# A change to a kernel

A Trainium2 kernel in raw Bass. Each change is traced through the code before it is run; then its result is given, and at the end why.

## The inputs

From the reference program:

~~~python
D_MODEL = 1024
BATCH = 1
SEQ = 512
DEPTH = 1
SG_WIDTH = 512
SG_GROUPS = 8
SG_GROUP_DIM = SG_WIDTH // SG_GROUPS
CHUNK = 128
CV_WIDTH = 512
CV_KERNEL = 31
SB_HEADS = 8
SB_HEAD_DIM = 64
SB_WIDTH = SB_HEADS * SB_HEAD_DIM
Q_BLOCK = 128
N_BRANCH = 3
D_FF = 2816
FFN_KERNEL = 3
IN_COLS = 2 * SG_WIDTH + 2 * CV_WIDTH + 3 * SB_WIDTH + N_BRANCH * D_MODEL
EPS = 1e-6
D_RNN = 1024
N_RNN_BLOCKS = 8
RNN_BLOCK = D_RNN // N_RNN_BLOCKS
CONV_WIDTH = 4
LRU_C = 8.0
HEAD_DIM = 64
N_Q_HEADS = 16
N_KV_HEADS = 4
Q_PER_KV = N_Q_HEADS // N_KV_HEADS
D_ATTN = N_Q_HEADS * HEAD_DIM
D_KV = N_KV_HEADS * HEAD_DIM
WINDOW = 128
BLOCK = 128
ROPE_DIM = HEAD_DIM // 4
ROPE_THETA = 500000.0
NORM_EPS = 1e-6
OFF_RNN_X = 0
OFF_RNN_G = OFF_RNN_X + D_RNN
OFF_Q = OFF_RNN_G + D_RNN
OFF_K = OFF_Q + D_ATTN
OFF_V = OFF_K + D_KV
OFF_ATTN_G = OFF_V + D_KV
OFF_MERGE_R = OFF_ATTN_G + D_ATTN
OFF_MERGE_A = OFF_MERGE_R + D_MODEL
D_IN = OFF_MERGE_A + D_MODEL
_drawn_inputs = setup_inputs
def setup_inputs(seed=0):
    out = dict(first_inputs(seed))
    for name, value in second_inputs(seed + 1).items():
        if name != "x":
            out[name + "_2"] = value
    return out
def setup_inputs(seed=0):
    import zlib
    import numpy as np
    out = dict(_drawn_inputs(seed))
    spreads = {}
    factors = {'sg_ln_g': 4.952,
     'sg_ln_b': 4.713,
     'cv_ln_g': 2.93,
     'cv_ln_b': 3.515,
     'q_norm_g': 7.554,
     'k_norm_g': 7.9,
     'norm_g_2': 8.0,
     'conv_b_2': 5.558,
     'lru_b_a_2': 42.343,
     'lru_b_x_2': 35.286,
     'attn_sinks_2': 38.72,
     'final_norm_g_2': 8.086}
    for name, (base, spread) in spreads.items():
        noise = np.random.default_rng([zlib.crc32(name.encode()), seed]).standard_normal(out[name].shape)
        drawn = base * np.exp(spread * noise) if base else spread * noise
        out[name] = __import__('jax').numpy.asarray(drawn.astype(out[name].dtype))
    for name, factor in factors.items():
        out[name] = (out[name] * factor).astype(out[name].dtype)
    return out
~~~

## The kernel

This version passes the check below. Parts that the changes do not touch are left out, as marked.

~~~python
import math
from contextlib import ExitStack
import concourse.bass as bass
from concourse import mybir
F32 = mybir.dt.float32
F32R = mybir.dt.float32r
ALU = mybir.AluOpType
ACT = mybir.ActivationFunctionType
AX = mybir.AxisListType
P = 128
SEQ = 512
TT = SEQ // P
D = 1024
KD = D // P
# ... lines 15 to 19 left out
DH = 64
D_FF = 2816
NF = D_FF // P
# ... lines 23 to 26 left out
KVH = 4
# ... lines 28 to 36 left out
U_C = U_B + 12
U_D = U_C + 36
U_E = U_D + 8
U_F = U_E + 2 * NF
U_G = U_F + NF
U_GA = U_G + 12
U_GR = U_GA + 8
U_H = U_GR + 16
# ... lines 45 to 52 left out
DR_F = DR_E + 2 * NF
DR_G = DR_F + KD
DR_GA = DR_G + 12
DR_GR = DR_GA + 8
DR_H = DR_GR + 16
# ... lines 58 to 80 left out
S_ATT = 140
# ... lines 82 to 94 left out
def program(nc, x, ln1_g, w_in, b_gate, sg_ln_g, sg_ln_b, sg_w, sg_b, w_a_out, cv_w, cv_b, cv_ln_g,
# ... lines 96 to 100 left out
    def at(name, shape, dt, kb):
        size = 4 * math.prod(shape[1:])
        assert base + int(kb * 1024) + size <= 229344, name
        return nc.alloc_sbuf_tensor_at(name, shape, dt, offset=base + int(kb * 1024))
    with ExitStack() as ctx:
# ... lines 106 to 108 left out
        XH = at("XH", [P, KD, SEQ], F32R, 48)
        XL = at("XL", [P, KD, SEQ], F32R, 64)
# ... lines 111 to 117 left out
        RBC = at("RBC", [P, SEQ], F32, 86)
        SGB = at("SGB", [P, KW, P], F32, 88)
        SMALL = at("SMALL", [P, 256], F32, 90)
# ... lines 121 to 126 left out
        QK = at("QK", [P, 2, TT, W], F32, 96)
        MERG = at("MERG", [P, KD, SEQ], F32, 96)
        XCM = at("XCM", [P, KD, SEQ], F32, 112)
        QKT = at("QKT", [P, 2, KW, SEQ], F32, 112)
        VATT = at("VATT", [P, TT, W], F32, 128)
        VSG = at("VSG", [P, TT, W], F32, 136)
        TG1 = at("TG1", [P, SEQ], F32, 144)
        CPAD = at("CPAD", [P, KW, 544], F32, 146)
        CACC = at("CACC", [P, KW, SEQ], F32, 155)
        UU = at("UU", [P, KW, SEQ], F32, 163)
        ATT = at("ATT", [P, KW, SEQ], F32, 171)
# ... lines 138 to 148 left out
        TMPY = at("TMPY", [P, SEQ], F32, 203)
        X1 = at("X1", [P, KD, SEQ], F32, 112)
# ... lines 151 to 157 left out
        YA = at("YA", [P, KD, SEQ], F32, 96)
        Q2 = at("Q2", [P, TT, D], F32, 128)
        YR = at("YR", [P, KD, SEQ], F32, 128)
        KDUP = at("KDUP", [P, TT, KVH, 2 * DH], F32, 144)
        LRUW = at("LRUW", [P, 2 * KD, P], F32, 144)
# ... lines 163 to 186 stand in the diff
        XSCR = nc.dram_tensor("x_channel_major", [P, KD * SEQ], F32, kind="Internal").ap()
        def sem(name):
            return ctx.enter_context(nc.semaphore(name))
        landed = [sem("landed0"), sem("landed1")]
# ... lines 191 to 196 stand in the diff
        ss_clear = sem("ss_clear")
        hi_done, lo_done = sem("hi_done"), sem("lo_done")
        unit_done = sem("unit_done")
        drained = sem("drained")
# ... lines 201 to 226 left out
        rope_ready, rt_t, q2t_ready = sem("rope_ready"), sem("rt_t"), sem("q2t_ready")
        ya_silu = sem("ya_silu")
        uc_first, uc_ready, bd_done = sem("uc_first"), sem("uc_ready"), sem("bd_done")
        gate_ri, tanh_ready, a_exp, a_sq = sem("gate_ri"), sem("tanh_ready"), sem("a_exp"), sem("a_sq")
# ... lines 231 to 240 stand in the diff
        quad_done, down_done, out_done = sem("quad_done"), sem("down_done"), sem("out_done")
        x2t_t, x2t_ready, fin_sq, fin_ms, fin_sd, fin_ready = (
# ... lines 243 to 257 left out
        def rows(w, r0, nr, c0, ncol):
            return w[0, r0 * P:(r0 + nr) * P, c0:c0 + ncol].rearrange("(k p) c -> p k c", p=P)
        def transfers():
# ... lines 261 to 277 left out
            for half in range(2):
                yield rows(w_down, NF - 4, 4, half * 512, 512)
            for c0 in (IN2_Q, IN2_Q + 512, IN2_KV):
                for r0 in (0, 4):
                    yield rows(w_in_2, r0, 4, c0, 512)
            for m in range(4):
                yield rows(w_in_2, 0, 8, IN2_GA + m * 256, 256)
            for m in range(4):
# ... lines 286 to 294 stand in the diff
        block = ctx.enter_context(nc.Block())
        @block.sync
        def _(sp):
            xt = x.rearrange("o (t p) d -> p (o t) d", p=P)
            for t in range(TT):
                sp.dma_start(XTOK[:, t, :], xt[:, t, :]).then_inc(x_in[t], 16)
            for p, src in enumerate(transfers()):
# ... lines 302 to 318 left out
                if p == U_C // 2 + 6:
                    sp.wait_ge(xscr_out, 16)
                    sp.wait_ge(sc_done, HEADS)
                    sp.dma_start(X1[:].rearrange("p k s -> p (k s)"), XSCR).then_inc(xres_in, 16)
                if p == U_GR // 2 + 1:
                    sp.wait_ge(q2t_ready, KD + KVH)
                    sp.dma_start(LRUW[:, 0:KD, :], lru_w_a_2[0].rearrange("n c d -> c n d"))\
# ... lines 326 to 331 stand in the diff
            for t in range(TT):
                sp.wait_ge(fin_ready, t + 1)
                sp.dma_start(out.rearrange("o (t p) d -> p (o t) d", p=P)[:, t, :], XT2[:, t, :])\
                  .then_inc(stored, 16)
            sp.wait_ge(stored, 16 * TT)
        @block.gpsimd
        def _(pool):
# ... lines 339 to 373 left out
            pool.memset(AM[:, 1:3, :], 0.0).then_inc(gchain, 1)
            n += 2
            pool.wait_ge(gchain, n)
            pool.affine_select(out=AM[:, 1, :], in_=AM[:, 1, :], compare_op=ALU.is_gt, fill=-BIG,
                               base=0, pattern=[[1, P]], channel_multiplier=-1).then_inc(consts, 1)
            pool.affine_select(out=AM[:, 2, :], in_=AM[:, 2, :], compare_op=ALU.is_ge, fill=-BIG,
# ... lines 380 to 402 stand in the diff
                n, r = src.shape[0], c
                assert r // P == (r + n - 1) // P
                act.dma_start(ROWS[r % P:r % P + n, r // P, :], src).then_inc(vec_in, 16)
# ... lines 406 to 429 left out
            def link(ins):
                nonlocal ns
                ins.then_inc(schain, 1)
                ns += 1
                act.wait_ge(schain, ns)
            def hi(n, i=0):
                act.wait_ge(landed[n // 2 % 2], 16 * (n // 4 + 1) + 16 * i)
                if n >= 4:
                    act.wait_ge(unit_done, n - 3 + 4 * i)
                act.activation(ring(WH, n), staged(n), ACT.Copy).then_inc(hi_done, 1)
# ... lines 440 to 512 left out
            for b in range(3):
                if b == 0:
                    act.wait_ge(tg_used, 8)
                    act.wait_ge(av_done, HEADS)
                    src = UU
                elif b == 1:
                    act.wait_ge(att_read, HEADS)
                    src = ATT
# ... lines 521 to 622 left out
            for m in range(KD):
                hi(U_GA + m + 4)
                act.wait_ge(rt_t, m + 1 + max(0, m - 4))
                act.activation(Q2T[:, m, :], PS[:, 4 + m % 2, :], ACT.Copy).then_inc(q2t_ready, 1)
                if m >= 4:
                    act.wait_ge(rt_t, 2 * m - 2)
                    act.activation(K2T[:, m - 4, P:], PS[:, 6 + m % 2, :], ACT.Copy)\
# ... lines 630 to 638 stand in the diff
                        act.activation(buf[:, par, idx, :], buf[:, par, idx, :], ACT.Exp,
                                       bias=SMALL[:, c0 + 4 + j:c0 + 5 + j],
                                       accum_out=SMALL[:, c0 + 12 + j:c0 + 13 + j])\
# ... lines 642 to 651 stand in the diff
            def first_tap(c):
                act.wait_ge(drained, DR_GR + 4 * (c // 2) + c % 2 + 1)
                if c >= 2:
                    act.wait_ge(iu_ready, c - 1)
                    act.wait_ge(bsq_ready, c - 1)
                act.activation(UC[c % 2][:], UP2[:, c % 2, 4:516], ACT.Identity,
                               scale=col(V_CW2 + 3 * KD + c), bias=col(V_CB2 + c))\
                   .then_inc(uc_first, 1)
# ... lines 660 to 667 left out
            def rec_exp(c):
                act.wait_ge(gate_ri, 2 * c + 2)
                act.activation(YR[:, c, :], RR[c % 2][:], ACT.Exp,
                               scale=SMALL[:, S_NSP8 + c:S_NSP8 + c + 1]).then_inc(a_exp, 1)
                act.activation(RR[c % 2][:], RR[c % 2][:], ACT.Tanh,
                               scale=SMALL[:, S_SP8 + c:S_SP8 + c + 1]).then_inc(tanh_ready, 1)
            def rec_root(c):
# ... lines 675 to 738 stand in the diff
                               .rearrange("p b c -> p (b c)"), ACT.Copy).then_inc(x2t_ready, 1)
            for i in range(4):
                hi(U_O + i + 4)
# ... lines 742 to 754 left out
        def _(dve):
            nv = 0
            def link(ins):
                nonlocal nv
                ins.then_inc(vchain, 1)
                nv += 1
                dve.wait_ge(vchain, nv)
            def lo(n, i=0):
                dve.wait_ge(hi_done, n + 1 + 4 * i)
                dve.tensor_tensor(ring(WL, n), staged(n), ring(WH, n).bitcast(F32), ALU.subtract)\
                   .then_inc(lo_done, 1)
# ... lines 766 to 798 left out
            for n in range(U_A, U_B + 4):
# ... lines 800 to 805 left out
                if n >= 4:
                    if t == 0:
                        dve.wait_ge(unit_done, U_A + 4 * j + 4)
                    dst = (QK[:, 0, t, :], QK[:, 1, t, :], VSG[:, t, :], VATT[:, t, :])[j]
# ... lines 810 to 857 left out
            def taps(k):
                nonlocal taps_done
                for _ in range(k):
# ... lines 861 to 869 left out
                    else:
                        dve.wait_ge(c_tap, taps_done - 1)
                        ins = dve.scalar_tensor_tensor(
# ... lines 873 to 886 left out
            for i in range(12):
                dve.wait_ge(unit_done, U_B + i + 1)
                if i in (0, 1, 4, 5):
                    c = i % 4 + (2 if i >= 4 else 0)
                    dst = CPAD[:, c, 32:]
# ... lines 892 to 949 left out
            for b in range(3):
                for q in range(2):
                    for r in range(6):
# ... lines 953 to 997 left out
                        if b == 1 and q == 1 and r == 3:
                            for c in range(KW):
                                dve.wait_ge(c_sq, c + 1)
                                if c:
                                    dve.wait_ge(c_ssum, c)
                                    ins = dve.tensor_tensor(TG0[:], TG0[:], TG1[:], ALU.add)
# ... lines 1004 to 1132 left out
            for v, nh in ((Q2[:].rearrange("p t (h d) -> p t h d", d=DH), 16),
# ... lines 1134 to 1144 left out
                link(dve.tensor_tensor(r_[3], a, sin, ALU.mult))
                dve.tensor_tensor(a, r_[0], r_[1], ALU.subtract).then_inc(rope_ready, 1)
                dve.tensor_tensor(b2, r_[2], r_[3], ALU.add).then_inc(rope_ready, 1)
            dve.wait_ge(rope_ready, 4)
            dve.tensor_copy(KDUP[:, :, :, DH:], KDUP[:, :, :, 0:DH]).then_inc(rope_ready, 1)
            for m in range(KD):
# ... lines 1151 to 1191 stand in the diff
                    ins = dve.scalar_tensor_tensor(
                        UC[c % 2][:], UP2[:, c % 2, 1 + j:1 + j + SEQ], col(V_CW2 + KD * j + c),
                        UC[c % 2][:], ALU.mult, ALU.add)
                    if j:
                        link(ins)
                    else:
                        ins.then_inc(uc_ready, 1)
            def rec_square(c):
                dve.wait_ge(a_sq, c + 1)
                dve.wait_ge(tanh_ready, c + 1)
                dve.scalar_tensor_tensor(RR[c % 2][:], UC[c % 2][:], 1.0, RR[c % 2][:], ALU.add,
                                         ALU.mult).then_inc(bsq_ready, 1)
            def rec_scan(c):
                dve.wait_ge(bsqrt, c + 1)
                dve.wait_ge(iu_ready, c + 1)
# ... lines 1207 to 1295 stand in the diff
            for t in range(TT):
                dve.wait_ge(x2t_ready, t + 1)
                v = XT2[:, t, 0:512]
                dve.tensor_tensor(v, PS[:, t, :], v, ALU.add).then_inc(drained, 1)
# ... lines 1300 to 1313 left out
        def _(pe):
            def mm(out_, lhsT, rhs, start, stop):
                return pe.matmul(out_, lhsT, rhs, start=start, stop=stop, skip_group_check=True)
# ... lines 1317 to 1323 left out
            def cm_unit(n, bank, mh, ml, i=0, ready=None):
                unit(n, i)
                wh, wl = ring(WH, n), ring(WL, n)
                for k in range(KD):
                    if ready:
                        ready(k)
                    last = split_mm(PS[:, bank, :], wh[:, k, :], wl[:, k, :], mh[:, k, :], ml[:, k, :],
                                    k == 0, k == KD - 1)
                last.then_inc(unit_done, 1)
# ... lines 1333 to 1356 left out
            def x_parts(e):
                def ready(k):
                    pe.wait_ge(xh_ready, KD * e + k + 1)
                    pe.wait_ge(xl_ready, KD * e + k + 1)
# ... lines 1361 to 1368 left out
            def tr(out_, in_):
                return pe.transpose(out_, in_, IDENT[:])
# ... lines 1371 to 1397 left out
            for i in range(12):
# ... lines 1399 to 1417 left out
                if 0 <= h < HEADS:
                    pe.wait_ge(a_ready, h + 1)
                    rows_ = slice(DH * (h % 2), DH * (h % 2) + DH)
# ... lines 1421 to 1435 left out
                if 0 <= h < HEADS:
# ... lines 1437 to 1443 left out
                    rows_ = slice(DH * (h % 2), DH * (h % 2) + DH)
# ... lines 1445 to 1460 left out
            def branch(b, i, ln):
                n0 = U_C + 12 * b
# ... lines 1463 to 1506 left out
            for m in range(KD):
                pe.wait_ge(drained, DR_D - 7 + m if m < 4 else DR_D + m - 3)
                def ready(k):
                    pe.wait_ge(mh_ready, k + 1)
                    pe.wait_ge(ml_ready, k + 1)
# ... lines 1512 to 1544 left out
            for half in range(2):
                n0 = U_G - 4 + 2 * half
# ... lines 1547 to 1589 left out
            def block_diagonal(c):
                pe.wait_ge(uc_ready, c + 1)
                if c:
                    pe.wait_ge(gate_ri, 2 * c)
                else:
# ... lines 1595 to 1678 stand in the diff
                pe.wait_ge(m2l_ready, k + 1)
            x_tokens(0)
            x_tokens(1)
            for u in range(4):
                tm_unit(U_O + u, u, 0, M2H, M2L, m2_parts, lambda t: pe.wait_ge(drained, DR_O))
# ... lines 1684 to 1707 left out
    return np.concatenate([np.cos(ang), np.sin(ang)], axis=1).astype(np.float32)
def kernel(**inputs):
# ... lines 1710 to 1716 stand in the diff
            for name, a in arrays.items()]
    out = nc.dram_tensor("out", inputs["x"].shape, F32, kind="ExternalOutput").ap()
# ... lines 1719 to 1721 left out
~~~

## The check

Each version is built for the chip and then run in the instruction-level simulator with its race detector on. The run must end, and the outputs must be finite and agree with the reference within bounds. A version can fail by a data race, a semaphore race, a deadlock, NaN or inf, wrong values, a read of memory that it has not written, or a refusal by the build. The simulator fills memory that was never written with NaN and refuses most reads of bytes that still belong to an earlier tile.

## Change 1, to the kernel above

~~~diff
--- before.py
+++ after.py
@@ -163,24 +163,27 @@
         V2 = at("V2", [P, TT, 256], F32, 152)
         Q2T = at("Q2T", [P, KD, SEQ], F32, 156)
         K2T = at("K2T", [P, KVH, P + SEQ], F32, 172)
-        AM = at("AM", [P, 3, P], F32, 182)
-        S2 = [at("S2A", [P, 2, 2, 256], F32, 183.5), None]
-        PT = at("PT", [P, 2, 2, 2, P], F32, 187.5)
-        UP2 = at("UP2", [P, 2, 516], F32, 191.5)
-        RT = at("RT", [P, 4, SEQ], F32, 196)
-        S2[1] = at("S2B", [P, 2, 2, 256], F32, 195.625)
-        RR = [at(f"RR{i}", [P, SEQ], F32, 199.625 + 2 * i) for i in range(2)]
-        II = [at(f"II{i}", [P, SEQ], F32, 203.625 + 2 * i) for i in range(2)]
+        AM = at("AM", [P, 3, P], F32, 82.5)
+        S2 = [at("S2A", [P, 2, 2, 256], F32, 182), at("S2B", [P, 2, 2, 256], F32, 190)]
+        PT = at("PT", [P, 2, 2, 2, P], F32, 186)
+        UP2 = at("UP2", [P, 2, 516], F32, 194)
+        RT = at("RT", [P, 4, SEQ], F32, 199)
+        RR = [at(f"RR{i}", [P, SEQ], F32, 198.0625 + 2 * i) for i in range(2)]
+        II = [at(f"II{i}", [P, SEQ], F32, 202.0625 + 2 * i) for i in range(2)]
+        GT = at("GT", [P, 4, SEQ], F32, 206.0625)
+        GS2 = at("GS2", [P, 4, SEQ], F32, 214.0625)
         UC = [at("UC0", [P, SEQ], F32, 80.5), at("UC1", [P, SEQ], F32, 88)]
-        GT = at("GT", [P, 2, SEQ], F32, 91)
-        BH2 = at("BH2", [P, KD, SEQ], F32R, 156)
-        BL2 = at("BL2", [P, KD, SEQ], F32R, 172)
-        MERG2 = at("MERG2", [P, KD, SEQ], F32, 128)
-        GS2 = at("GS2", [P, 2, SEQ], F32, 144)
+        SIG = at("SIG", [P, 2, SEQ], F32, 91)
+        BHR = at("BHR", [P, KD, SEQ], F32R, 112)
+        BLR = at("BLR", [P, KD, SEQ], F32R, 128)
+        BHA = at("BHA", [P, KD, SEQ], F32R, 156)
+        BLA = at("BLA", [P, KD, SEQ], F32R, 96)
+        MERG2 = at("MERG2", [P, KD, SEQ], F32, 198.0625)
+        TMP2 = at("TMP2", [P, SEQ], F32, 144)
         FG = at("FG", [P, D], F32, 148)
-        TMP2 = at("TMP2", [P, SEQ], F32, 152)
-        M2H = at("M2H", [P, KD, SEQ], F32R, 96)
-        M2L = at("M2L", [P, KD, SEQ], F32R, 188)
+        M2H = at("M2H", [P, KD, SEQ], F32R, 112)
+        M2L = at("M2L", [P, KD, SEQ], F32R, 128)
+        XRES = at("XRES", [P, KD, SEQ], F32, 172)
         XT2 = at("XT2", [P, TT, D], F32, 48)
         SQF = at("SQF", [P, D], F32, 64)
         PS = ctx.enter_context(nc.psum_tensor("PS", [P, 8, 512], F32))
@@ -191,6 +194,7 @@
         x_in = [sem(f"x_in{t}") for t in range(TT)]
         vec_in, bc_in, sgw_in = sem("vec_in"), sem("bc_in"), sem("sgw_in")
         xscr_out, xres_in = sem("xscr_out"), sem("xres_in")
+        x1_out, x1_in = sem("x1_out"), sem("x1_in")
         lruw_in, fg_in, stored = sem("lruw_in"), sem("fg_in"), sem("stored")
         consts = sem("consts")
         ss_added = sem("ss_added")
@@ -231,10 +235,12 @@
         bsq_ready, bsqrt, iu_ready, h_ready = (sem("bsq_ready"), sem("bsqrt"), sem("iu_ready"),
                                                sem("h_ready"))
         yr_ready, yg_sig, yg_ready = sem("yr_ready"), sem("yg_sig"), sem("yg_ready")
+        s2_rcp = sem("s2_rcp")
         s2_mask, qk2_done, s2_max, s2_exp, s2_ready, pt_t, pt_ready, pv_done, pv_read = (
             sem("s2_mask"), sem("qk2_done"), sem("s2_max"), sem("s2_exp"), sem("s2_ready"),
             sem("pt_t"), sem("pt_ready"), sem("pv_done"), sem("pv_read"))
         c_tap, y_tap = sem("c_tap"), sem("y_tap")
+        bha_ready, bla_ready = sem("bha_ready"), sem("bla_ready")
         bh2_ready, bl2_ready, gs2_ready, merged2 = (sem("bh2_ready"), sem("bl2_ready"),
                                                     sem("gs2_ready"), sem("merged2"))
         m2h_ready, m2l_ready = sem("m2h_ready"), sem("m2l_ready")
@@ -286,9 +292,11 @@
                 yield rows(w_in_2, 0, 8, IN2_U + m * 256, 256)
                 yield rows(w_in_2, 0, 8, IN2_G + m * 256, 256)
             for c0, w in ((IN2_MR, w_rnn_out_2), (IN2_MA, w_attn_out_2)):
-                for m in range(4):
-                    yield rows(w_in_2, 0, 8, c0 + m * 256, 256)
-                    yield rows(w, 0, 8, m * 256, 256)
+                for quad in range(2):
+                    for h in range(2):
+                        yield rows(w_in_2, 0, 8, c0 + quad * 512 + h * 256, 256)
+                    for h in range(2):
+                        yield rows(w, 0, 8, quad * 512 + h * 256, 256)
             for c in range(2):
                 for r0 in (0, 4):
                     yield rows(w_o_2, r0, 4, c * 512, 512)
@@ -326,6 +334,13 @@
                       .then_inc(lruw_in, 16)
                     sp.dma_start(LRUW[:, KD:, :], lru_w_x_2[0].rearrange("n c d -> c n d"))\
                       .then_inc(lruw_in, 16)
+                if p == U_G // 2 + 4:
+                    sp.wait_ge(drained, DR_G)
+                    sp.dma_start(XSCR, X1[:].rearrange("p k s -> p (k s)")).then_inc(x1_out, 16)
+                if p == U_H // 2 + 12:
+                    sp.wait_ge(x1_out, 16)
+                    sp.wait_ge(pv_read, 16)
+                    sp.dma_start(XRES[:].rearrange("p k s -> p (k s)"), XSCR).then_inc(x1_in, 16)
                 if p == U_H // 2 + 2:
                     sp.wait_ge(bd_done, KD)
                     sp.dma_start(FG[:], final_norm_g_2.partition_broadcast(P)).then_inc(fg_in, 16)
@@ -380,23 +395,35 @@
                                base=0, pattern=[[-1, P]], channel_multiplier=1).then_inc(consts, 1)
             pool.memset(K2T[:, :, 0:P], 0.0).then_inc(consts, 1)
             pool.memset(UP2[:, :, 0:4], 0.0).then_inc(consts, 1)
-            for m in range(KD // 2):
-                pool.wait_ge(yg_sig, 2 * m + 2)
-                pool.tensor_tensor(GT[:], GT[:], UP2[:, :, 4:516], ALU.mult).then_inc(yg_ready, 1)
-                for c in (2 * m, 2 * m + 1):
-                    pool.wait_ge(gate_ri, 2 * c + 2)
-                    pool.tensor_tensor(II[c % 2][:], II[c % 2][:], UC[c % 2][:], ALU.mult)\
-                        .then_inc(iu_ready, 1)
-                for c in (2 * m, 2 * m + 1):
-                    pool.wait_ge(a_exp, c + 1)
-                    pool.wait_ge(iu_ready, c + 1)
-                    pool.tensor_tensor(UC[c % 2][:], YR[:, c, :], YR[:, c, :], ALU.mult)\
-                        .then_inc(a_sq, 1)
-                pool.wait_ge(yg_ready, m + 1)
-                for c in (2 * m, 2 * m + 1):
-                    pool.wait_ge(h_ready, c + 1)
-                    pool.tensor_tensor(YR[:, c, :], YR[:, c, :], GT[:, c % 2, :], ALU.mult)\
-                        .then_inc(yr_ready, 1)
+            def window_scale(w):
+                v = S2[w % 2][:].rearrange("p a b c -> p (a b) c")
+                r = SMALL[:, S_ATT + 20 * (w % 2) + 16:S_ATT + 20 * (w % 2) + 20]
+                pool.wait_ge(s2_rcp, w + 1)
+                pool.tensor_tensor(v, v, r.unsqueeze(2).broadcast_to([P, 4, 256]), ALU.mult)\
+                    .then_inc(s2_ready, 1)
+            for j in range(33):
+                m, q = divmod(j, 4)
+                if q == 0 and 0 < m <= KD // 2:
+                    for c in (2 * m - 2, 2 * m - 1):
+                        pool.wait_ge(gate_ri, 2 * c + 2)
+                        pool.tensor_tensor(II[c % 2][:], II[c % 2][:], UC[c % 2][:], ALU.mult)\
+                            .then_inc(iu_ready, 1)
+                    for c in (2 * m - 2, 2 * m - 1):
+                        pool.wait_ge(a_exp, c + 1)
+                        pool.wait_ge(iu_ready, c + 1)
+                        pool.tensor_tensor(UC[c % 2][:], YR[:, c, :], YR[:, c, :], ALU.mult)\
+                            .then_inc(a_sq, 1)
+                    pool.wait_ge(yg_sig, 2 * m)
+                    g = GT[:, 2 * ((m - 1) % 2):2 * ((m - 1) % 2) + 2, :]
+                    pool.tensor_tensor(g, g, SIG[:], ALU.mult).then_inc(yg_ready, 1)
+                if j % 2 and j < 32:
+                    window_scale(j // 2)
+                if q == 3 and 0 < m <= KD // 2:
+                    for c in (2 * m - 2, 2 * m - 1):
+                        pool.wait_ge(yg_ready, m)
+                        pool.wait_ge(h_ready, c + 1)
+                        pool.tensor_tensor(YR[:, c, :], YR[:, c, :], GT[:, c % 4, :], ALU.mult)\
+                            .then_inc(yr_ready, 1)
         @block.scalar
         def _(act):
             def vec_rows(c, src):
@@ -630,9 +657,9 @@
                        .then_inc(q2t_ready, 1)
                 act.wait_ge(drained, DR_GA + m + 1)
                 act.activation(YA[:, m, :], YA[:, m, :], ACT.Silu).then_inc(ya_silu, 1)
-            def window_exp(s):
-                buf, c0 = S2[s % 2], S_ATT + 20 * (s % 2)
-                act.wait_ge(s2_max, s + 1)
+            def window_exp(w):
+                buf, c0 = S2[w % 2], S_ATT + 20 * (w % 2)
+                act.wait_ge(s2_max, w + 1)
                 for par in range(2):
                     for idx in range(2):
                         j = 2 * par + idx
@@ -642,10 +669,10 @@
                            .then_inc(s2_exp, 1)
                 act.activation(SMALL[:, c0 + 8:c0 + 12], SMALL[:, c0 + 8:c0 + 12],
                                ACT.Exp).then_inc(s2_exp, 1)
-            def window_pt(s):
-                act.wait_ge(pt_t, s + 1)
-                if s > 0:
-                    act.wait_ge(pv_done, s)
+            def window_pt(w):
+                act.wait_ge(pt_t, w + 1)
+                if w > 0:
+                    act.wait_ge(pv_done, w)
                 act.activation(PT[:].rearrange("p a b c d -> p (a b c d)"),
                                PS[:, 4:6, :].rearrange("p b c -> p (b c)"), ACT.Copy)\
                    .then_inc(pt_ready, 1)
@@ -675,64 +702,67 @@
                 act.wait_ge(bsq_ready, c + 1)
                 act.activation(RR[c % 2][:], RR[c % 2][:], ACT.Sqrt).then_inc(bsqrt, 1)
             def rnn_hi(ks):
+                act.wait_ge(x1_out, 16)
                 for k in ks:
                     act.wait_ge(yr_ready, k + 1)
-                    act.activation(BH2[:, k, :], YR[:, k, :], ACT.Copy).then_inc(bh2_ready, 1)
+                    act.activation(BHR[:, k, :], YR[:, k, :], ACT.Copy).then_inc(bh2_ready, 1)
+            def att_hi(ks):
+                act.wait_ge(qk2_done, 16)
+                for k in ks:
+                    act.wait_ge(pv_read, 4 * (k // 2) + 4)
+                    act.activation(BHA[:, k, :], YA[:, k, :], ACT.Copy).then_inc(bha_ready, 1)
+            def merge_gates(h):
+                for g in (h - 1, h):
+                    act.wait_ge(drained, DR_H + g + 1)
+                    act.activation(GS2[:, g % 4, :], GS2[:, g % 4, :], ACT.Sigmoid)\
+                       .then_inc(gs2_ready, 1)
+            def merge_high(m):
+                act.wait_ge(merged2, m + 1)
+                act.activation(M2H[:, m, :], MERG2[:, m, :], ACT.Copy).then_inc(m2h_ready, 1)
             act.wait_ge(consts, 13)
-            for s in range(16 + 3):
-                m, q = divmod(s, 4)
-                if s < 16:
-                    hi(U_GR + s + 4)
-                if 2 <= s < 18:
-                    window_pt(s - 2)
-                if q == 0 and m:
+            for j in range(48):
+                m, q = divmod(j, 4)
+                h = j - 16
+                hi(U_GR + j + 4)
+                if j % 2 and 3 <= j < 35:
+                    window_pt((j - 3) // 2)
+                if q == 0 and 0 < m <= KD // 2:
                     rec_sigmoid(2 * m - 1)
-                if q == 2 and s < 16:
+                if q == 1 and j < 16:
+                    first_tap(2 * m)
+                if q == 2 and j < 16:
                     first_tap(2 * m + 1)
-                if s < 16:
-                    window_exp(s)
-                if q == 0 and m:
+                if j % 2 == 0 and j < 32:
+                    window_exp(j // 2)
+                if q == 0 and 0 < m <= KD // 2:
                     rec_exp(2 * m - 2)
                     rec_exp(2 * m - 1)
-                if q == 1 and s < 16:
-                    first_tap(2 * m)
-                if q == 1 and m:
+                if q == 1 and 0 < m <= KD // 2:
                     rec_root(2 * m - 2)
                     rec_root(2 * m - 1)
-                if s == 17:
-                    act.wait_ge(qk2_done, 16)
-                    rnn_hi(range(5))
-                if q == 3 and s < 16:
+                if q == 3 and j < 16:
                     rec_sigmoid(2 * m)
                     for c in (2 * m, 2 * m + 1):
                         act.wait_ge(drained, DR_GR + 4 * m + 2 + c % 2 + 1)
-                        if c % 2 == 0:
-                            act.wait_ge(uc_ready, 2 * m + 2)
-                        act.activation(UP2[:, c % 2, 4:516], GT[:, c % 2, :], ACT.Sigmoid)\
+                        if m:
+                            act.wait_ge(yg_ready, m)
+                        act.activation(SIG[:, c % 2, :], GT[:, c % 4, :], ACT.Sigmoid)\
                            .then_inc(yg_sig, 1)
-            def merge_body(i0, i=0):
-                for r in range(4):
-                    hi(U_H + 4 * i0 + r + 4, i)
-                    if r < 2:
-                        act.wait_ge(drained, DR_H + 4 * i0 + r + 1 + 4 * i)
-                        act.activation(GS2[:, r, :], GS2[:, r, :], ACT.Sigmoid).then_inc(gs2_ready, 1)
-                if i0 >= 4:
-                    for m in (2 * i0 - 8, 2 * i0 - 7):
-                        act.wait_ge(merged2, m + 1 + 2 * i)
-                        act.activation(M2H[:, bass.ds(m + 2 * i, 1), :], MERG2[:, bass.ds(m + 2 * i, 1), :],
-                                       ACT.Copy).then_inc(m2h_ready, 1)
-            rnn_hi(range(5, KD))
-            merge_body(0)
-            with act.Fori(0, 3) as i:
-                merge_body(1, i)
-            act.wait_ge(unit_done, U_H + 16)
-            act.wait_ge(pv_read, 16)
-            for k in range(KD):
-                act.activation(BH2[:, k, :], YA[:, k, :], ACT.Copy).then_inc(bh2_ready, 1)
-            merge_body(4)
-            with act.Fori(0, 2) as i:
-                merge_body(5, i)
-            merge_body(7)
+                if h >= 0 and h % 8 in (1, 3):
+                    merge_gates(h)
+                if j == 18:
+                    rnn_hi(range(6))
+                if j == 19:
+                    rnn_hi((6, 7))
+                if j == 33:
+                    att_hi(range(6))
+                if j == 35:
+                    att_hi((6, 7))
+                if h >= 20 and h % 8 >= 4 and (h % 8 > 4):
+                    merge_high(4 * (h // 8 - 2) + h % 8 - 5)
+                if h in (24,):
+                    merge_high(3)
+            merge_high(7)
             for t in range(TT):
                 act.wait_ge(x2t_t, t + 1)
                 act.activation(XT2[:, t, :], PS[:, 4 + 2 * (t % 2):6 + 2 * (t % 2), :]
@@ -1151,41 +1181,38 @@
                 dve.wait_ge(unit_done, U_GA + m + 1)
                 dve.tensor_tensor(YA[:, m, :], PS[:, m % 2, :], RBC[:], ALU.mult).then_inc(drained, 1)
                 lo(U_GA + m + 4)
-            def window_read(s):
-                g, nb = divmod(s, TT)
-                dve.wait_ge(pv_done, s + 1)
+            def window_read(w):
+                g, nb = divmod(w, TT)
+                dve.wait_ge(pv_done, w + 1)
                 ya = YA[:, 2 * g:2 * g + 2, nb * P:(nb + 1) * P]
-                dve.tensor_tensor(ya, PS[:, 2, 0:256].rearrange("p (i q) -> p i q", q=P), ya, ALU.mult)\
+                dve.tensor_tensor(ya, PS[:, 4, 0:256].rearrange("p (i q) -> p i q", q=P), ya, ALU.mult)\
                    .then_inc(pv_read, 1)
-            def att(s, c, n=4):
-                return SMALL[:, S_ATT + 20 * (s % 2) + c:S_ATT + 20 * (s % 2) + c + n]
-            def window_max(s):
-                g, nb = divmod(s, TT)
-                buf = S2[s % 2]
-                dve.wait_ge(qk2_done, s + 1)
-                if s >= 2:
-                    dve.wait_ge(pt_t, s - 1)
+            def att(w, c, n=4):
+                return SMALL[:, S_ATT + 20 * (w % 2) + c:S_ATT + 20 * (w % 2) + c + n]
+            def window_max(w):
+                g, nb = divmod(w, TT)
+                buf = S2[w % 2]
+                dve.wait_ge(qk2_done, w + 1)
+                if w >= 2:
+                    dve.wait_ge(pt_t, w - 1)
                 mask = AM[:, 1:3, :] if nb else AM[:, 0:3:2, :]
                 for par in range(2):
                     dve.tensor_tensor(buf[:, par].rearrange("p i (b c) -> p i b c", b=2),
                                       PS[:, 6 + par, :].rearrange("p (i b c) -> p i b c", i=2, b=2),
                                       mask.unsqueeze(1).broadcast_to([P, 2, 2, P]),
                                       ALU.add).then_inc(s2_mask, 1)
-                dve.wait_ge(s2_mask, 2 * s + 2)
-                link(dve.tensor_reduce(att(s, 0).rearrange("p (a b) -> p a b", a=2), buf[:], AX.X, ALU.max))
+                dve.wait_ge(s2_mask, 2 * w + 2)
+                link(dve.tensor_reduce(att(w, 0).rearrange("p (a b) -> p a b", a=2), buf[:], AX.X, ALU.max))
                 sink = SINK[:, 4 * g:4 * g + 4].rearrange("p (i a) -> p a i", a=2)
-                m2 = att(s, 0).rearrange("p (a b) -> p a b", a=2)
+                m2 = att(w, 0).rearrange("p (a b) -> p a b", a=2)
                 link(dve.tensor_tensor(m2, m2, sink, ALU.max))
-                dve.tensor_scalar(att(s, 4), att(s, 0), -1.0, None, ALU.mult)
-                dve.tensor_tensor(att(s, 8).rearrange("p (a b) -> p a b", a=2), sink, m2, ALU.subtract)\
+                dve.tensor_scalar(att(w, 4), att(w, 0), -1.0, None, ALU.mult)
+                dve.tensor_tensor(att(w, 8).rearrange("p (a b) -> p a b", a=2), sink, m2, ALU.subtract)\
                    .then_inc(s2_max, 1)
-            def window_norm(s):
-                dve.wait_ge(s2_exp, 5 * s + 5)
-                link(dve.tensor_tensor(att(s, 16), att(s, 12), att(s, 8), ALU.add))
-                link(dve.reciprocal(att(s, 16), att(s, 16)))
-                v = S2[s % 2][:].rearrange("p a b c -> p (a b) c")
-                dve.tensor_tensor(v, v, att(s, 16).unsqueeze(2).broadcast_to([P, 4, 256]), ALU.mult)\
-                   .then_inc(s2_ready, 1)
+            def window_rcp(w):
+                dve.wait_ge(s2_exp, 5 * w + 5)
+                link(dve.tensor_tensor(att(w, 16), att(w, 12), att(w, 8), ALU.add))
+                dve.reciprocal(att(w, 16), att(w, 16)).then_inc(s2_rcp, 1)
             def rec_conv(c):
                 dve.wait_ge(uc_first, c + 1)
                 for j in (2, 1, 0):
@@ -1207,89 +1234,87 @@
                 link(dve.tensor_tensor(RR[c % 2][:], RR[c % 2][:], II[c % 2][:], ALU.mult))
                 dve.tensor_tensor_scan(YR[:, c, :], YR[:, c, :], RR[c % 2][:], 0.0, ALU.mult, ALU.add)\
                    .then_inc(h_ready, 1)
+            def rnn_low(ks):
+                for k in ks:
+                    dve.wait_ge(bh2_ready, k + 1)
+                    dve.tensor_tensor(BLR[:, k, :], YR[:, k, :], BHR[:, k, :].bitcast(F32),
+                                      ALU.subtract).then_inc(bl2_ready, 1)
+            def att_low(ks):
+                for k in ks:
+                    dve.wait_ge(bha_ready, k + 1)
+                    dve.tensor_tensor(BLA[:, k, :], YA[:, k, :], BHA[:, k, :].bitcast(F32),
+                                      ALU.subtract).then_inc(bla_ready, 1)
+            def merge_low(m):
+                dve.wait_ge(m2h_ready, m + 1)
+                dve.tensor_tensor(M2L[:, m, :], MERG2[:, m, :], M2H[:, m, :].bitcast(F32),
+                                  ALU.subtract).then_inc(m2l_ready, 1)
+            def drain(j):
+                m, q = divmod(j, 4)
+                h = j - 16
+                dve.wait_ge(unit_done, U_GR + j + 1)
+                if j < 16:
+                    if q < 2:
+                        dst = UP2[:, q, 4:516]
+                    else:
+                        dst = GT[:, 2 * (m % 2) + q - 2, :]
+                        if m >= 2:
+                            dve.wait_ge(yr_ready, 2 * m + q - 5)
+                    dve.tensor_tensor(dst, PS[:, j % 2, :], RBC[:], ALU.mult).then_inc(drained, 1)
+                elif h % 8 < 4:
+                    if h >= 8:
+                        dve.wait_ge(drained, DR_H + h - 3)
+                    dve.tensor_tensor(GS2[:, h % 4, :], PS[:, j % 2, :], RBC[:], ALU.mult)\
+                       .then_inc(drained, 1)
+                else:
+                    mm = 4 * (h // 8 % 2) + h % 4
+                    dve.wait_ge(gs2_ready, 4 * (h // 8) + h % 4 + 1)
+                    if h < 16:
+                        dve.tensor_tensor(MERG2[:, mm, :], PS[:, j % 2, :], GS2[:, h % 4, :], ALU.mult)\
+                           .then_inc(drained, 1)
+                    else:
+                        if mm:
+                            dve.wait_ge(merged2, mm)
+                        dve.tensor_tensor(TMP2[:], PS[:, j % 2, :], GS2[:, h % 4, :], ALU.mult)\
+                           .then_inc(drained, 1)
+                        dve.wait_ge(drained, DR_H + h + 1)
+                        dve.tensor_tensor(MERG2[:, mm, :], MERG2[:, mm, :], TMP2[:], ALU.add)\
+                           .then_inc(merged2, 1)
             dve.wait_ge(consts, 13)
             dve.wait_ge(ya_silu, KD)
-            for s in range(19):
-                m, q = divmod(s, 4)
-                if s < 16:
-                    dve.wait_ge(unit_done, U_GR + s + 1)
-                    if q < 2:
-                        dst = UP2[:, q, 4:516]
-                        if m:
-                            dve.wait_ge(yg_ready, m)
-                    else:
-                        dst = GT[:, q - 2, :]
-                        if m:
-                            dve.wait_ge(yr_ready, 2 * m + q - 3)
-                    dve.tensor_tensor(dst, PS[:, s % 2, :], RBC[:], ALU.mult).then_inc(drained, 1)
-                if s >= 3:
-                    window_read(s - 3)
-                if s < 16:
-                    lo(U_GR + s + 4)
-                if q == 1 and m:
+            for j in range(48):
+                m, q = divmod(j, 4)
+                h = j - 16
+                drain(j)
+                lo(U_GR + j + 4)
+                if h >= 20 and h % 8 > 4:
+                    merge_low(4 * (h // 8 - 2) + h % 8 - 5)
+                if h == 24:
+                    merge_low(3)
+                if j % 2 == 0 and 4 <= j < 36:
+                    window_read(j // 2 - 2)
+                if j % 2 == 0 and j < 32:
+                    window_max(j // 2)
+                if j % 2 and j < 32:
+                    window_rcp(j // 2)
+                if q == 1 and 0 < m <= KD // 2:
                     rec_square(2 * m - 2)
                     rec_square(2 * m - 1)
-                if s < 16:
-                    window_max(s)
-                if 1 <= s <= 16:
-                    window_norm(s - 1)
-                if q == 2 and s < 16:
+                if q == 1 and j < 16:
+                    rec_conv(2 * m)
+                if q == 2 and j < 16:
                     rec_conv(2 * m + 1)
-                if q == 1 and s < 16:
-                    rec_conv(2 * m)
-                if q in (1, 2) and m:
-                    rec_scan(2 * m + q - 3)
-                if s == 18:
-                    dve.wait_ge(qk2_done, 16)
-                    for k in range(5):
-                        dve.wait_ge(bh2_ready, k + 1)
-                        dve.tensor_tensor(BL2[:, k, :], YR[:, k, :], BH2[:, k, :].bitcast(F32),
-                                          ALU.subtract).then_inc(bl2_ready, 1)
-            def low_parts(src, ks, n0):
-                for k in ks:
-                    dve.wait_ge(bh2_ready, n0 + k + 1)
-                    dve.tensor_tensor(BL2[:, k, :], src[:, k, :], BH2[:, k, :].bitcast(F32),
-                                      ALU.subtract).then_inc(bl2_ready, 1)
-            def merge_body(i0, i=0):
-                for r in range(4):
-                    n = U_H + 4 * i0 + r
-                    dve.wait_ge(unit_done, n + 1 + 4 * i)
-                    if r < 2:
-                        if i0:
-                            dve.wait_ge(drained, DR_H + 4 * i0 + r - 1 + 4 * i)
-                        dve.tensor_tensor(GS2[:, r, :], PS[:, r, :], RBC[:], ALU.mult)\
-                           .then_inc(drained, 1)
-                    else:
-                        m = 2 * (i0 % 4) + r - 2
-                        tile = MERG2[:, bass.ds(m + 2 * i, 1), :]
-                        if i0 >= 4 and m:
-                            dve.wait_ge(merged2, m + 2 * i)
-                        dve.wait_ge(gs2_ready, 2 * i0 + r - 1 + 2 * i)
-                        dst = tile if i0 < 4 else TMP2[:].unsqueeze(1)
-                        dve.tensor_tensor(dst, PS[:, r:r + 1, :], GS2[:, r - 2:r - 1, :], ALU.mult)\
-                           .then_inc(drained, 1)
-                        if i0 >= 4:
-                            dve.wait_ge(drained, DR_H + 4 * i0 + r + 1 + 4 * i)
-                            dve.tensor_tensor(tile, tile, TMP2[:].unsqueeze(1), ALU.add)\
-                               .then_inc(merged2, 1)
-                    lo(n + 4, i)
-                if i0 >= 4:
-                    for m in (2 * i0 - 8, 2 * i0 - 7):
-                        dve.wait_ge(m2h_ready, m + 1 + 2 * i)
-                        dve.tensor_tensor(M2L[:, bass.ds(m + 2 * i, 1), :],
-                                          MERG2[:, bass.ds(m + 2 * i, 1), :],
-                                          M2H[:, bass.ds(m + 2 * i, 1), :].bitcast(F32),
-                                          ALU.subtract).then_inc(m2l_ready, 1)
-            low_parts(YR, range(5, KD), 0)
-            merge_body(0)
-            with dve.Fori(0, 3) as i:
-                merge_body(1, i)
-            dve.wait_ge(pv_read, 16)
-            low_parts(YA, range(KD), KD)
-            merge_body(4)
-            with dve.Fori(0, 2) as i:
-                merge_body(5, i)
-            merge_body(7)
+                if (q == 3 and 0 < m < KD // 2) or j == 18:
+                    rec_scan(2 * m - 2)
+                    rec_scan(2 * m - 1)
+                if j == 18:
+                    rnn_low(range(6))
+                if j == 19:
+                    rnn_low((6, 7))
+                if j == 34:
+                    att_low(range(6))
+                if j == 35:
+                    att_low((6, 7))
+            merge_low(7)
             for i in range(4):
                 lo(U_O + i + 4)
             dve.wait_ge(unit_done, U_O + 4)
@@ -1595,84 +1620,78 @@
                     pe.wait_ge(lruw_in, 32)
                 mm(PS[:, 2, :], LRUW[:, c, :], UC[c % 2][:], True, True)
                 mm(PS[:, 3, :], LRUW[:, KD + c, :], UC[c % 2][:], True, True).then_inc(bd_done, 1)
-            for s in range(19):
-                if s < 16:
-                    pe.wait_ge(drained, DR_GR + s - 1)
-                    cm_unit(U_GR + s, s % 2, XH, XL)
-                elif s < 18:
-                    pe.wait_ge(drained, DR_GR + s - 1)
-                    cm_unit(U_H + s - 16, s % 2, XH, XL)
-                if s >= 3:
-                    g, nb = divmod(s - 3, TT)
-                    pe.wait_ge(pt_ready, s - 2)
-                    if s >= 4:
-                        pe.wait_ge(pv_read, s - 3)
-                        pe.wait_ge(gate_ri, 2 * (s // 4) + 2 * ((s - 1) // 4))
-                    kbs = (0, 1) if nb else (1,)
+            def window_scores(w):
+                g, nb = divmod(w, TT)
+                if w == 0:
+                    pe.wait_ge(q2t_ready, KD + KVH)
+                    pe.wait_ge(consts, 13)
+                else:
+                    pe.wait_ge(s2_mask, 2 * w)
+                for par in range(2):
+                    rows_ = slice(par * DH, (par + 1) * DH)
+                    for idx in range(2):
+                        last = mm(PS[:, 6 + par, idx * 256:idx * 256 + 256],
+                                  Q2T[rows_, 2 * g + idx, nb * P:(nb + 1) * P],
+                                  K2T[rows_, g, nb * P:nb * P + 256], True, True)
+                last.then_inc(qk2_done, 1)
+            def window_turn(w):
+                pe.wait_ge(s2_ready, w + 1)
+                if w:
+                    pe.wait_ge(pt_ready, w)
+                    pe.wait_ge(pv_read, w)
+                else:
+                    pe.wait_ge(q2t_ready, KD + KVH)
+                for kb in range(2):
                     for par in range(2):
-                        for kb in kbs:
-                            last = mm(PS[par * DH:(par + 1) * DH, 2, 0:256],
-                                      V2[:, nb - 1 + kb, g * DH:(g + 1) * DH],
-                                      PT[:, kb, par].rearrange("p i q -> p (i q)"),
-                                      kb == kbs[0], kb == 1)
-                    last.then_inc(pv_done, 1)
-                if 2 <= s < 18:
-                    pe.wait_ge(s2_ready, s - 1)
-                    if s >= 3:
-                        pe.wait_ge(pt_ready, s - 2)
-                    else:
-                        pe.wait_ge(q2t_ready, KD + KVH)
-                    for kb in range(2):
-                        for par in range(2):
-                            for idx in range(2):
-                                c = (2 * par + idx) * P
-                                last = tr(PS[:, 4 + kb, c:c + P],
-                                          S2[s % 2][:, par, idx, kb * P:(kb + 1) * P])
-                    last.then_inc(pt_t, 1)
-                if s < 16:
-                    g, nb = divmod(s, TT)
-                    if s == 0:
-                        pe.wait_ge(q2t_ready, KD + KVH)
-                        pe.wait_ge(consts, 13)
-                    if s >= 1:
-                        pe.wait_ge(s2_mask, 2 * s)
-                    for par in range(2):
-                        rows_ = slice(par * DH, (par + 1) * DH)
                         for idx in range(2):
-                            last = mm(PS[:, 6 + par, idx * 256:idx * 256 + 256],
-                                      Q2T[rows_, 2 * g + idx, nb * P:(nb + 1) * P],
-                                      K2T[rows_, g, nb * P:nb * P + 256], True, True)
-                    last.then_inc(qk2_done, 1)
-                if s % 4 == 3 or s and s % 4 == 0:
-                    pe.wait_ge(pv_read, s - 2)
-                    block_diagonal(s // 2 - 1)
-            def merge_body(i0, i):
-                for r in range(2 if i0 == 0 else 0, 4):
-                    if i0 == 0:
-                        pe.wait_ge(gate_ri, 2 * KD)
-                    else:
-                        pe.wait_ge(drained, DR_H + 4 * i0 - 4 + r + 1 + 4 * i)
-                    n = U_H + 4 * i0 + r
-                    if r < 2:
-                        cm_unit(n, r, XH, XL, 4 * i)
-                    else:
-                        def ready(k):
-                            pe.wait_ge(bh2_ready, 2 * i0 + k + 1)
-                            pe.wait_ge(bl2_ready, 2 * i0 + k + 1)
-                        cm_unit(n, r, BH2, BL2, 4 * i, ready if i0 in (0, 4) and r == 2 else None)
-            merge_body(0, 0)
-            with pe.Fori(0, 3) as i:
-                merge_body(1, i)
-            merge_body(4, 0)
-            with pe.Fori(0, 3) as i:
-                merge_body(5, i)
+                            c = (2 * par + idx) * P
+                            last = tr(PS[:, 4 + kb, c:c + P], S2[w % 2][:, par, idx, kb * P:(kb + 1) * P])
+                last.then_inc(pt_t, 1)
+            def window_values(w):
+                g, nb = divmod(w, TT)
+                pe.wait_ge(pt_ready, w + 1)
+                kbs = (0, 1) if nb else (1,)
+                for par in range(2):
+                    for kb in kbs:
+                        last = mm(PS[par * DH:(par + 1) * DH, 4, 0:256],
+                                  V2[:, nb - 1 + kb, g * DH:(g + 1) * DH],
+                                  PT[:, kb, par].rearrange("p i q -> p (i q)"),
+                                  kb == kbs[0], kb == 1)
+                last.then_inc(pv_done, 1)
+            def rnn_parts(k):
+                pe.wait_ge(bh2_ready, k + 1)
+                pe.wait_ge(bl2_ready, k + 1)
+            def att_parts(k):
+                pe.wait_ge(bha_ready, k + 1)
+                pe.wait_ge(bla_ready, k + 1)
+            for j in range(48):
+                m, q = divmod(j, 4)
+                h = j - 16
+                pe.wait_ge(drained, DR_GR + j - 1)
+                if h < 0 or h % 8 < 4:
+                    cm_unit(U_GR + j, j % 2, XH, XL)
+                elif h < 16:
+                    cm_unit(U_GR + j, j % 2, BHR, BLR, 0, rnn_parts if h == 4 else None)
+                else:
+                    cm_unit(U_GR + j, j % 2, BHA, BLA, 0, att_parts if h == 20 else None)
+                if j % 2 and 3 <= j < 35:
+                    window_turn((j - 3) // 2)
+                if j % 2 == 0 and 4 <= j < 36:
+                    window_values(j // 2 - 2)
+                if j % 2 == 0 and j < 32:
+                    window_scores(j // 2)
+                if q == 3 and j < 16:
+                    block_diagonal(2 * m)
+                if q == 0 and 0 < m <= KD // 2:
+                    block_diagonal(2 * m - 1)
             pe.wait_ge(pv_read, 16)
+            pe.wait_ge(x1_in, 16)
             def x_tokens(t):
                 if t >= 2:
                     pe.wait_ge(x2t_ready, t - 1)
                 for k in range(KD):
                     last = tr(PS[:, 4 + 2 * (t % 2) + k // 4, k % 4 * P:(k % 4 + 1) * P],
-                              X1[:, k, t * P:(t + 1) * P])
+                              XRES[:, k, t * P:(t + 1) * P])
                 last.then_inc(x2t_t, 1)
             def m2_parts(k):
                 pe.wait_ge(m2h_ready, k + 1)
@@ -1710,7 +1729,7 @@
     import numpy as np
     import concourse.bacc as bacc
     from concourse.bass_utils import run_bass_kernel_spmd
-    nc = bacc.Bacc("TRN2", target_bir_lowering=False, num_devices=1)
+    nc = bacc.Bacc("TRN2", target_bir_lowering=False, num_devices=1, dynamic_dma_scratch_size=1024)
     arrays = {f"in_{name}": np.ascontiguousarray(inputs[name]) for name in INPUTS}
     arrays["in_rope"] = rope_table()
     args = [nc.dram_tensor(name, a.shape, mybir.dt.from_np(a.dtype), kind="ExternalInput").ap()
~~~

### Trace

1. Hunks in order.
 - Layout: `AM` to 82.5; `S2A`/`PT`/`S2B`/`UP2` to 182–198.03; `RT` 199; `RR`, `II` 198.06–206.06; `GT` (4 rows) 206.06, `GS2` (4 rows) 214.06; `SIG` 91; `BHR`/`BLR` 112/128; `BHA`/`BLA` 156/96; `MERG2` 198.06; `TMP2` 144; `M2H`/`M2L` 112/128; `XRES` 172.
 - Semaphores: `x1_out`, `x1_in`, `s2_rcp`, `bha_ready`, `bla_ready`.
 - Transfers: merge weights by quads.
 - sync: X1 spilled to `XSCR`, reloaded into `XRES`.
 - gpsimd, scalar, vector, tensor: one loop each, of 48 trips (33 on gpsimd); a window every second trip; PV output in PSUM bank 4; softmax scale on gpsimd.
 - Build: `dynamic_dma_scratch_size=1024`.

2. Space. The highest end is `GS2`: 214.0625 KiB + 8192 B = 227392 B. The limit is 229344, so `base` may be at most 1952. Previously `II[1]` ended at 207.625 KiB = 212608 B, so the old base was at most 16736, which fits a 16384 B scratch plus at most 352 B. With a 1024 B scratch that gives at most 1376, total 228768. The line setting `base` is left out; the arithmetic fits if it follows the scratch. The printed DMAs issue from sync and scalar, and the Trainium skill puts descriptor rings in SBUF only for GPSIMD-issued DMA.

3. Overlaps inside the new layout. `K2T` ends at 182, `S2A` 182–186, `PT` 186–190, `S2B` 190–194, `UP2` 194 plus 4128 B = 198.03, `RR0` at 198.0625. None cross. `AM` is 82.5–84, after `UC0` (80.5–82.5) and below `RBC` at 86. Who held 82.5 in the first half, and what gpsimd awaits before its memset, are left out.

4. Unit and drain counts. Transfers per projection: two gate, two output, two gate, two output; two units each. So h 0–3 gates, 4–7 outputs, and so on to 31, and `mm = 4 * (h // 8 % 2) + h % 4` gives h=4→0, 15→7, 20→0, 31→7. One `drained` per trip makes DR_H + 32, as the removed loops gave. PE waits `DR_GR + j - 1`, so unit j-2 has left bank `j % 2`.

5. Does `GT` get overwritten early? Trip q=2, m=2 (j=10) writes row 0, last used by c=0, and waits `yr_ready` 2m+q-5 = 1. q=3 waits 2, for c=1. Those increments come from gpsimd at j=7. `c % 4` equals `2*(m%2)+q-2`. `SIG` is rewritten only after `yg_ready` m. `UP2` lost its `yg_ready` wait, but sigmoid no longer writes there. Its scalar reader `first_tap` is covered because vector waited `uc_first` in `rec_conv`. Closed.

6. Window pipeline. Window w: scores j=2w, max j=2w, exp j=2w, reciprocal and scale j=2w+1, turn and PT copy j=2w+3, values and read j=2w+4. Bank 4: values(w) waits `pt_ready` w+1, so scalar has read the transposes; turn(w+1) waits `pv_read` w+1. `S2[w%2]` refill waits `pt_t` w-1, which is turn(w-2), PE j=2w-1. gpsimd's `s2_rcp` follows vector's wait on `5*w+5`, and the exponentials precede it. `PT` overwrite waits `pv_done` w. The start flags go to separate partition halves; the skill says groups in different quadrants are independent.

7. Recurrence order. At j=4m scalar does `rec_sigmoid(2m-1)`, needing `block_diagonal(2m-1)` on PE in the same trip, which needs `uc_ready` from vector j=4m-2 and `gate_ri` 2c from scalar j=4m-1. At j=4m+1 scalar's `first_tap(2m)` waits `bsq_ready` 2m-1; vector runs `rec_square` before `rec_conv(2m)`, and that needs only `a_sq` and `tanh_ready` from trip 4m. No cycle. `rec_scan` moved to q=3: scans 0,1 at j=7, 4,5 at j=15, 6,7 at j=18.

8. Does `rec_sigmoid(2m)`, at scalar j=4m+3, overwrite `RR[0]` before `rec_scan(2m-2)` reads it in vector's j=4m+3? The old `pe.wait_ge(pv_read, s - 2)` before `block_diagonal` is gone, and it also happened to order this. The body of `rec_sigmoid` is left out, so a wait on `h_ready` there cannot be read. If it waits, there is no cycle: of scalar's trip j=4m+3 vector's scan needs only `hi(U_GR + j + 4)`, issued first in the trip; `bsqrt` is from j=4m+1. Nothing printed shows a failure.

9. RNN split. `rnn_hi` waits `x1_out` 16 before writing `BHR` over X1. The spill waits `drained` DR_G and stands at units U_G+8, beyond what that needs. `BLR` is `YR` itself: element k reads and writes the same bytes on one instruction. Trip 18 needs `yr_ready` 6 (gpsimd j=7,11,15); trip 19 needs 8 (gpsimd j=19, after `window_scale(9)`, fed by vector j=19, which precedes `rnn_low((6, 7))`). PE waits all eight at j=20.

10. Attention split. `BHA` covers `Q2T`; scalar waits `qk2_done` 16 (PE j=30) at j=33. k=5 needs `pv_read` 12 (j=26); k=6,7 at j=35 need 16, read at vector j=34 before `att_low`. That read needs `window_pt(15)`, which precedes `att_hi` at j=33. PE uses them at j=36.

11. Merge. `MERG2` covers `RR`, `II`, `GT`; first write j=20 follows the scans and `rnn_low`, and rows 4–7 come at j=28 after `GT`'s last use at gpsimd j=19. `GS2` rewrite at h=8 waits DR_H+5, the product at h=4. The output wait at h=4 is `gs2_ready` 1; at h=31, 16. `TMP2` reuse waits `merged2` mm. `merge_high(0)` at h=21 follows `merged2` 1, after unit h=20, so PE has finished with `BHR`/`BLR`; m runs 0–2, 3 at h=24, 4–6, then 7.

12. sync waits. `XRES` load waits `x1_out` and `pv_read` 16, which follow the last reads of `K2T`, `S2A` and `PT`. It stands at units h=24,25, first staged by scalar at j=36; `pv_read` 16 falls at j=34, so no cycle. `FG` waits `bd_done` KD, met at PE j=16, and that needs scalar only through j=15. PE waits `x1_in` before the transposes of `XRES`.

13. The added gpsimd work is SBUF-only, so legal as to memory. Forecast: no failing line is found. The riskiest access is `BHR` over X1, closed by `act.wait_ge(x1_out, 16)`; the residue is hidden lines (`rec_sigmoid`, earlier tenants of 82.5, `base`). A pass is expected.

Verdict before the run: it passes the check (chance of passing: 77 in 100).

### Result

The version passed the check. It also gave the right result on a Trainium2 chip.

## Why change 1 passed

A near version deadlocked:

~~~text
DeadlockException: Deadlock detected!
simulate(): machine quiescent with 29 timeline(s) still parked — deadlock:
  core 0 I-1652: parked on SemWait { wait: SyncWait { sync_type: semaphore, id: 191, ant_name: Some("bsq_ready"), wait_mode: sem_ge_imm, wait_value: Some(1), wait_reg: None }, receive_overhead_ns: 8 }
  core 0 I-337: parked on SemWait { wait: SyncWait { sync_type: semaphore, id: 120, ant_name: Some("lo_done"), wait_mode: sem_ge_imm, wait_value: Some(170), wait_reg: None }, receive_overhead_ns: 0 }
[cut]
~~~

From that version to this one:

~~~diff
--- before.py
+++ after.py
@@ -1297,11 +1297,11 @@
                 if j % 2 and j < 32:
                     window_rcp(j // 2)
+                if q == 1 and 0 < m <= KD // 2:
+                    rec_square(2 * m - 2)
+                    rec_square(2 * m - 1)
                 if q == 1 and j < 16:
                     rec_conv(2 * m)
                 if q == 2 and j < 16:
                     rec_conv(2 * m + 1)
-                if q == 1 and 0 < m <= KD // 2:
-                    rec_square(2 * m - 2)
-                    rec_square(2 * m - 1)
                 if (q == 3 and 0 < m < KD // 2) or j == 18:
                     rec_scan(2 * m - 2)
~~~

The recurrence ties scalar and vector in both directions, and that is where the new loop could most easily have broken. In trip j = 5 (m = 1, q = 1) scalar issues `first_tap(2)`. For c = 2 it waits `act.wait_ge(bsq_ready, c - 1)`, a value of 1, because `UC[0]` is still an operand of `rec_square(0)`. Vector raises `bsq_ready` only in `rec_square`, while `rec_conv(2)` waits `dve.wait_ge(uc_first, c + 1)`, a value of 3, which only `first_tap(2)` supplies.

Here `rec_square(2 * m - 2)` and `rec_square(2 * m - 1)` stand before `rec_conv(2 * m)`. They need `a_sq` and `tanh_ready`; scalar issues the needed `rec_exp` in trip 4 and gpsimd the squares in its j = 4 step, so the order closes.

The near version put `rec_conv` first. Vector then waits for `uc_first` 3 and scalar for `bsq_ready` 1, each ahead of the instruction that would free the other. The message shows `bsq_ready` with `wait_value: Some(1)`; that this is `first_tap(2)` is likely, as `rec_root(0)` asks the same value but stands later on scalar. The wait on `lo_done` 170 is likely a consequence.

The rule comes from the code: each engine meets its waits in program order. The kernel before the change also ran `rec_square` before `rec_conv` in q = 1. The near version on a chip: not run.

The trace in hindsight. The forecast was right. Step 7 decided it: it set `first_tap(2m)` waiting for `bsq_ready` 2m-1 against vector's order of `rec_square` before `rec_conv(2m)`, the very order that the near version swaps. Step 13 named `BHR` over X1 as the riskiest access instead; the line it cites does hold, but the near version did not test it.

Steps 2, 3 and 8 rested on left-out lines: the one that sets `base`, the earlier tenants of 82.5, and the body of `rec_sigmoid`. The pass settles that the build accepts the space, and that the race detector finds neither the reuse of 82.5 nor that of `RR` unordered in this run; which line orders `RR` is still not shown.

To carry over. When per-trip work of two engines is re-interleaved and a buffer alternates between two slots, check for each engine that the call which frees a slot stands before the call that waits for the slot's next contents.
